# A change to a kernel

A Trainium2 kernel in Tile. Each change is traced through the code before it is run; then its result is given, and at the end why.

## The inputs

From the reference program:

~~~python
D_MODEL = 1024
BATCH = 1
SEQ = 1024
DEPTH = 1
N_MIXERS = 2
EPS = 1e-6
GDN_QK_HEADS = 8
GDN_V_HEADS = 16
GDN_HEAD_DIM = 128
GDN_CONV = 4
GDN_CHUNK = 64
GDN_QK_W = GDN_QK_HEADS * GDN_HEAD_DIM
GDN_V_W = GDN_V_HEADS * GDN_HEAD_DIM
GDN_CONV_W = 2 * GDN_QK_W + GDN_V_W
GDN_IN = GDN_CONV_W + GDN_V_W + 2 * GDN_V_HEADS
NSA_HEADS = 16
NSA_GROUPS = 4
NSA_HPG = NSA_HEADS // NSA_GROUPS
NSA_HEAD_DIM = 64
NSA_CMP_LEN = 32
NSA_CMP_STRIDE = 16
NSA_SLC_LEN = 64
NSA_TOP_K = 8
NSA_WINDOW = 512
NSA_QBLOCK = 128
NSA_Q_W = NSA_HEADS * NSA_HEAD_DIM
NSA_KV_W = NSA_GROUPS * NSA_HEAD_DIM
NSA_IN = 2 * NSA_Q_W + 6 * NSA_KV_W + 3 * NSA_HEADS
REL_BUCKETS = 32
REL_MAX_DIST = 128
NEG_INF = -1e30
kernel_name = 'hybrid_gdn_nsa_adaln'
_drawn_inputs = setup_inputs
def setup_inputs(seed: int = 0) -> dict:
    key = jax.random.key(seed)
    ks = jax.random.split(key, 20)
    n_a = (DEPTH + N_MIXERS - 1) // N_MIXERS
    n_b = DEPTH // N_MIXERS
    nrm = lambda k, shape, scale: jax.random.normal(k, shape, jnp.float32) * scale
    dt = jnp.exp(jax.random.uniform(ks[7], (n_a, GDN_V_HEADS), jnp.float32, math.log(1e-3), math.log(1e-1)))
    return {
        'x': nrm(ks[0], (BATCH, SEQ, D_MODEL), 1.0),
        'c': nrm(ks[1], (BATCH, D_MODEL), 1.0),
        'ada_w': nrm(ks[2], (DEPTH, D_MODEL, 3 * D_MODEL), D_MODEL ** -0.5),
        'ada_b': nrm(ks[3], (DEPTH, 3 * D_MODEL), 0.01),
        'norm_g': 1.0 + nrm(ks[4], (DEPTH, D_MODEL), 0.05),
        'gdn_w_in': nrm(ks[5], (n_a, D_MODEL, GDN_IN), D_MODEL ** -0.5),
        'gdn_conv_w': nrm(ks[6], (n_a, GDN_CONV, GDN_CONV_W), GDN_CONV ** -0.5),
        'gdn_a_log': jnp.log(jax.random.uniform(ks[8], (n_a, GDN_V_HEADS), jnp.float32, 1.0, 16.0)),
        'gdn_dt_bias': dt + jnp.log(-jnp.expm1(-dt)),
        'gdn_norm_w': 1.0 + nrm(ks[9], (n_a, GDN_HEAD_DIM), 0.05),
        'gdn_w_out': nrm(ks[10], (n_a, GDN_V_W, D_MODEL), GDN_V_W ** -0.5),
        'nsa_w_in': nrm(ks[11], (n_b, D_MODEL, NSA_IN), D_MODEL ** -0.5),
        'nsa_cmp_pos': nrm(ks[12], (n_b, 2, NSA_CMP_LEN, NSA_HEAD_DIM), 0.1),
        'nsa_cmp_w1': nrm(ks[13], (n_b, 2, NSA_CMP_LEN * NSA_HEAD_DIM, NSA_HEAD_DIM), (NSA_CMP_LEN * NSA_HEAD_DIM) ** -0.5),
        'nsa_cmp_w2': nrm(ks[14], (n_b, 2, NSA_HEAD_DIM, NSA_HEAD_DIM), NSA_HEAD_DIM ** -0.5),
        'nsa_w_out': nrm(ks[15], (n_b, NSA_Q_W, D_MODEL), NSA_Q_W ** -0.5),
        'rel_bias': nrm(ks[16], (REL_BUCKETS, NSA_HEADS), 0.5),
        'final_g': 1.0 + nrm(ks[17], (D_MODEL,), 0.05),
    }
def setup_inputs(seed=0):
    import zlib
    import numpy as np
    out = dict(_drawn_inputs(seed))
    spreads = {}
    factors = {'ada_b': 5.087}
    for name, (base, spread) in spreads.items():
        noise = np.random.default_rng([zlib.crc32(name.encode()), seed]).standard_normal(out[name].shape)
        drawn = base * np.exp(spread * noise) if base else spread * noise
        out[name] = jnp.asarray(drawn.astype(out[name].dtype))
    for name, factor in factors.items():
        out[name] = (out[name] * factor).astype(out[name].dtype)
    return out
~~~

## The kernel

This version passes the check below. Parts that the changes do not touch are left out, as marked.

~~~python
import itertools
from contextlib import ExitStack
import concourse.bass as bass
import concourse.tile as tile
from concourse import mybir
from concourse._compat import with_exitstack
from concourse.masks import make_identity
F32 = mybir.dt.float32
F32R = mybir.dt.float32r
BF16 = mybir.dt.bfloat16
AF = mybir.ActivationFunctionType
ALU = mybir.AluOpType
PSUM = bass.MemoryType.PSUM
DRAM = bass.MemoryType.DRAM
P = 128
EPS = 1e-6
NEG = -1e30
XB, WB = 8, 3
WA0 = 7
EV_ACT = (0, 1, 3, 5)
KV = (0, 0, 6, 6, 6, 6, 6, 7)
WARM = 14
PRE = (3, 5)
ND, ND0 = 3, 2
ZQ = (3, 2, 2, 2, 2, 2, 2, 1, 0)
RG = 1
LAG, ZB, WGB, OB = 3, 5, 2, 3
EARLY, NLAST = 4, 3
NE = 15
# ... lines 30 to 40 stand in the diff
        self.t0, self.end = t0, None
    def start(self):
        t = self.t0
        for a in self.after:
            if a.end is None:
                return None
            t = max(t, a.end + (LATS if a.eng == self.eng else LAT))
        return t
class Order:
    def __init__(self):
        self.now, self.table = 0, "silu"
        self.free = {"act": 0, "dve": 0, "pool": 0}
        self.queue = {"act": [], "dve": [], "pool": [], "sp": []}
        self.held = {}
    def put(self, eng, cost, fn, after=(), rank=1, table=None, holds=None):
        op = Op(eng, cost, fn, [a for a in after if a is not None], rank, table, self.now + LATE)
        self.queue[eng].append(op)
        if holds is not None:
            holds.append(op)
        return op
    def mark(self):
        op = Op()
        op.end = self.now
        return op
    def hold(self, tag, readers):
        ops = []
        self.held.setdefault(tag, []).append((ops, readers))
        return ops
    def avail(self, tag, bufs):
        left = [(o, n) for o, n in self.held.get(tag, []) if len(o) < n or any(not self.done(a) for a in o)]
        self.held[tag] = left
        return len(left) < bufs
    def done(self, *ops):
        return all(o is None or (o.end is not None and o.end + LATP <= self.now) for o in ops)
    def advance(self, upto):
        while True:
            best = None
            for eng, q in self.queue.items():
                if not q:
                    continue
                free = self.free.get(eng, 0)
                ready = [(max(t, free), op) for op in q[:80] if (t := op.start()) is not None]
# ... lines 83 to 86 left out
                if best is None or t < best[0]:
                    best = (t, eng, op)
            if best is None or best[0] > upto:
                return
            t, eng, op = best
            self.queue[eng].remove(op)
            op.fn()
            if op.table and op.table != self.table:
                t, self.table = t + TABLE, op.table
            op.end = t + op.cost
# ... lines 97 to 103 left out
def gdn_layer(ctx: ExitStack, tc: tile.TileContext, x, c, ada_w, ada_b, norm_g, w_in, conv_w, a_log, dt_bias,
              norm_w, w_out, final_g, out):
    nc = tc.nc
    B, T, D = x.shape
    KT = D // P
    NT = T // P
    HQ = 8
    HV = 16
    NTAP = conv_w.shape[1]
    TH = 512
    NHALF = T // TH
    NCT = 32
    Z0 = NCT * P
# ... lines 117 to 120 left out
    const = ctx.enter_context(tc.tile_pool(name="const", bufs=1))
    wpool = ctx.enter_context(tc.tile_pool(name="wpool", bufs=2))
# ... lines 123 to 133 left out
    nc.gpsimd.affine_select(triu, ones, pattern=[[1, P]], compare_op=ALU.is_ge, fill=0.0, base=0,
                            channel_multiplier=-1)
    mask = const.tile([P, P], F32, name="mask")
# ... lines 137 to 142 left out
    GS = [P, NT, HV]
    beta = const.tile(GS, F32, name="beta")
    ngc = const.tile(GS, F32, name="ngc")
# ... lines 146 to 153 left out
    def h_part(hf, part, dtype=F32R):
        name = f"h{hf}{part}"
        return hpool.tile([P, 4, TH], dtype, name=name, tag=name, bufs=1)
# ... lines 157 to 159 left out
        nc.gpsimd.tensor_tensor(lo, raw, hi.bitcast(F32), op=ALU.subtract)
    wv = w_in.rearrange("(k p) n -> p k n", p=P)
    ahead = {}
    def load_w(c0, m, pool, hi_tag="whi", lo_tag="wlo", bufs=2):
        if c0 in ahead:
            return ahead.pop(c0)
        hi = pool.tile([P, KT, P], F32R, name=hi_tag, tag=hi_tag, bufs=bufs)
        lo = pool.tile([P, KT, P], F32R, name=lo_tag, tag=lo_tag, bufs=bufs)
        for k4 in range(0, KT, 4):
            ks = slice(k4, k4 + 4)
            raw = wpool.tile([P, 4, P], F32, name="wraw", tag="wraw", bufs=3)
# ... lines 171 to 173 left out
    def project_k(w, m, half, ps, k):
        hi, lo = w
# ... lines 176 to 182 left out
        return pp.tile(list(shape), F32, name=tag, tag=tag, bufs=nbuf.get(tag, 1))
    p0 = ExitStack()
    q0 = p0.enter_context(tc.tile_pool(name="q0", bufs=1))
    rows = q0.tile([41, P], F32, name="rows")
# ... lines 187 to 235 left out
    def ada_slice(wa, accs, ks=range(KT), k0=0):
# ... lines 237 to 254 left out
    def modulate(i):
# ... lines 256 to 267 left out
        for hf in range(NHALF):
            s = slice(hf * TH, (hf + 1) * TH)
            nc.scalar.activation(xT[:, i, s], xT[:, i, s], AF.Identity, scale=scale_c[:, i:i + 1],
                                 bias=shift_c[:, i:i + 1])
# ... lines 272 to 279 left out
        for hf in range(NHALF):
# ... lines 281 to 285 left out
    def gates(ptb, held):
# ... lines 287 to 292 left out
        V = lambda fn, *after, cost=330: order.put("dve", cost, fn, after, rank=0)
        A = lambda fn, *after: order.put("act", 350, fn, after, table="exp")
        order.put("pool", 300, lambda: nc.gpsimd.tensor_tensor(below, ones, triu, op=ALU.subtract))
        h0 = order.put("act", 300, lambda: nc.scalar.copy(pba, ptb[:, :, 3 * HV:]), holds=held)
        h1 = order.put("act", 300, lambda: nc.scalar.copy(pbb, ptb[:, :, 2 * HV:3 * HV]), holds=held)
        h0 = V(lambda: nc.vector.tensor_tensor(pba, pba, ptb[:, :, HV:2 * HV], op=ALU.add), h0)
# ... lines 299 to 325 left out
        order.gc = order.put("sp", DMA, lambda: nc.sync.dma_start(out=gc_dram.rearrange("h n c -> (h n) c"), in_=grow),
                             (a,))
# ... lines 328 to 332 left out
        order.gate = (d, e, f, b)
# ... lines 334 to 340 left out
    def first_w(j, load=False):
        c0, m = first[j]
        if load:
            raw = q0.tile([P, D], F32, name="w0raw", tag="xt", bufs=XB)[:, :KT * m].rearrange("p (k n) -> p k n", n=m)
# ... lines 345 to 350 left out
    def first_lo(j):
        hi, lo = w0[j][:, :, 0], w0[j][:, :, 1]
        nc.vector.tensor_tensor(lo, raw0[j], hi.bitcast(F32), op=ALU.subtract)
# ... lines 354 to 364 left out
    with tc.manual_schedule(engines={nc.tensor.engine, nc.vector.engine, nc.scalar.engine, nc.gpsimd.engine}):
# ... lines 366 to 400 left out
        for i in range(KT):
# ... lines 402 to 410 left out
            for hf in range(NHALF):
                first_project(i, 2, hf)
            units += [(i, j, hf) for hf in range(NHALF) for j in range(2)]
            if i == 0:
# ... lines 415 to 417 left out
                nc.scalar.activation(nea, nea, AF.Exp)
            if i in PRE:
                c0 = (9, 1)[PRE.index(i)] * P
                ahead[c0] = load_w(c0, P, wpool)
# ... lines 422 to 425 left out
    cp = ctx.enter_context(tc.tile_pool(name="cp", bufs=2))
# ... lines 427 to 431 left out
    order = Order()
    order.table = "exp"
    act, vec, pool = (lambda fn, n, *after, **kw: order.put("act", AC.get(n, n), fn, after, **kw),
                      lambda fn, n, *after, **kw: order.put("dve", VC.get(n, n), fn, after, **kw),
                      lambda fn, n, *after, **kw: order.put("pool", n, fn, after, **kw))
    load = lambda fn, *after, **kw: order.put("sp", DMA, fn, after, **kw)
    done, free = order.done, lambda tag: order.avail(tag, nbuf.get(tag, 1))
    rings = {}
    def ring(tag, bufs):
        r = rings.setdefault(tag, [])
        r.append([])
        return (r[-bufs - 1] if len(r) > bufs else []), r[-1]
    class Conv:
        def __init__(self, ct):
            self.ct, self.prev = ct, None
        def __call__(self, ps, held, dst, before=(), tag="xb", bufs=2):
# ... lines 448 to 461 stand in the diff
                                                                     op1=ALU.add), 512, *d)]
            mine += d
            self.prev = xb, a
            return act(lambda: nc.scalar.activation(dst, dst, AF.Silu), 512, *d, table="silu")
    def new_kq():
        return [cp.tile([P, 2, TH], F32, name="kq", tag="kq", bufs=4) for _ in range(NHALF)]
    wq, wready = [], {}
    def loader():
        while True:
            yield lambda: bool(wq) and order.avail("w", 2)
            c0 = wq.pop(0)
            held = order.hold("w", 1)
            if c0 in ahead:
                wready[c0] = ahead.pop(c0), (), held
                continue
            hi = wpool.tile([P, KT, P], F32R, name="whi", tag="whi", bufs=2)
            lo = wpool.tile([P, KT, P], F32R, name="wlo", tag="wlo", bufs=2)
            ops = []
            for k4 in range(0, KT, 4):
                yield lambda: order.avail("wraw", 3)
                raw = wpool.tile([P, 4, P], F32, name="wraw", tag="wraw", bufs=3)
                r = order.hold("wraw", 1)
                ks = slice(k4, k4 + 4)
                d = load(lambda raw=raw, ks=ks, c0=c0: nc.sync.dma_start(out=raw, in_=wv[:, ks, c0:c0 + P]))
                a = act(lambda raw=raw, ks=ks, hi=hi: nc.scalar.copy(hi[:, ks], raw), 512, d, rank=2)
                ops.append(vec(lambda raw=raw, ks=ks, hi=hi, lo=lo: nc.vector.tensor_tensor(
                    lo[:, ks], raw, hi[:, ks].bitcast(F32), op=ALU.subtract), 720, a, rank=2, holds=r))
            wready[c0] = (hi, lo), ops, held
    def project(c0, half, last):
        yield lambda: c0 in wready and done(*wready[c0][1]) and free("pj")
        (hi, lo), _, held = wready[c0]
        ps, ph = bank("pj"), order.hold("pj", 1 if c0 >= Z0 else 2)
        for k in range(KT):
            for n, (a, b) in enumerate(((hi, h_hi), (hi, h_lo), (lo, h_hi))):
                nc.tensor.matmul(ps, lhsT=a[:, k], rhs=b[half][k // 4][:, k % 4], start=(k == 0 and n == 0),
                                 stop=(k == KT - 1 and n == 2))
                order.now += MM
                if k < KT - 1 or n < 2:
                    yield None
        if last:
            held.append(order.mark())
        return ps, ph
    def trans(readers):
        return bank("tr", (P, 4, P)), order.hold("tr", readers)
    class Group:
        def __init__(self, gi):
            self.kq, self.kqop = None, [[None, None] for _ in range(NHALF)]
            self.gated = [0, 0]
            self.passed = [Op() for _ in range(NHALF)]
            self.vop, self.ats, self.inverted = {}, None, [False, False]
            self.nop, self.TTop, self.normed, self.left = [], {}, False, None
        def gone(self):
            return self.left is not None and all(o.end is not None for o in self.left)
    def proj_kq(gi, G):
        G.kq = []
        old = Gs[gi - 2] if gi > 1 else None
        for j, ct in ((0, 8 + gi), (1, gi)):
            cv = Conv(ct)
            for hf in range(NHALF):
                if j == 0:
                    yield lambda: not old or done(old.passed[hf])
                    G.kq.append(cp.tile([P, 2, TH], F32, name="kq", tag="kq", bufs=4))
                ps, ph = yield from project(ct * P, hf, hf == NHALF - 1)
                G.kqop[hf][j] = cv(ps, ph, G.kq[hf][:, j], [old.passed[hf]] if old else [])
                yield None
    def norms(gi, G):
        G.em, G.ktok, G.rinv, G.oeps, G.brk, G.bkd, G.TT = [], [], [], [], [], [], []
        h0 = 2 * gi
        yield lambda: hasattr(order, "gate") and done(*order.gate, order.gc) and (gi < 2 or Gs[gi - 2].gone())
        em = cp.tile([P, 2, NT, P], F32, name="em", tag="em", bufs=2)
        d = load(lambda: nc.sync.dma_start(
            out=em.rearrange("p h n c -> p (h n c)"),
            in_=gc_dram[h0:h0 + 2].rearrange("h n c -> (h n c)")[None, :].to_broadcast([P, 2 * T])))
        d = order.put("sp", 2500, lambda: None, (d,))
        e = [vec(lambda n=n, h=h: nc.vector.scalar_tensor_tensor(
            em[:, h, n], em[:, h, n], ngc[:, n, h0 + h:h0 + h + 1], mask, op0=ALU.add, op1=ALU.add), 128, d, rank=2)
             for n in range(NT) for h in range(2)]
        G.emop = [[act(lambda x=em[:, h, n:n + 4]: nc.scalar.activation(x, x, AF.Exp), 512, *e[2 * n:2 * n + 8], rank=2,
                       table="exp") for h in range(2)] for n in range(0, NT, 4)]
        for hf in range(NHALF):
            yield from half_norms(h0, G, em, hf)
            yield None
        G.normed = True
    def half_norms(h0, G, em, hf):
        n0 = 4 * hf
        ssk = cp.tile([P, 4], F32, name="ssk", tag="ssk")
        ssq = cp.tile([P, 4], F32, name="ssq", tag="ssq")
        ktok = cp.tile([P, 4, P], F32, name="ktok", tag="ktok", bufs=4)
        yield lambda: G.kqop[hf][0] and done(G.kqop[hf][0]) and free("tr")
        pk, held = trans(5)
        for j in range(4):
            nc.tensor.transpose(pk[:, j], G.kq[hf][:, 0, j * P:(j + 1) * P], ident)
        order.now += TP
        kt = act(lambda: nc.scalar.copy(ktok, pk), 512, holds=held)
        k = [act(lambda j=j: nc.scalar.activation(pk[:, j], pk[:, j], AF.Square, accum_out=ssk[:, j:j + 1]), 282,
                 kt, holds=held) for j in range(4)]
        yield lambda: G.kqop[hf][1] and done(G.kqop[hf][1]) and free("tr")
        pq, held = trans(4)
        for j in range(4):
            nc.tensor.transpose(pq[:, j], G.kq[hf][:, 1, j * P:(j + 1) * P], ident)
        order.now += TP
        q = [act(lambda j=j: nc.scalar.activation(pq[:, j], pq[:, j], AF.Square, accum_out=ssq[:, j:j + 1]), 282,
                 holds=held) for j in range(4)]
# ... lines 565 to 568 left out
        d = vec(lambda: nc.vector.tensor_scalar_add(ssk, ssk, EPS), 150, *k)
        r = pool(lambda: nc.gpsimd.tensor_tensor(rinv, ssk, pos_half[:, :4], op=ALU.pow), 1000, d)
        d = vec(lambda: nc.vector.reciprocal(ssk, ssk), 180, r)
        o = vec(lambda: nc.vector.tensor_scalar(oeps, ssq, EPS, EPS * P, op0=ALU.add, op1=ALU.mult), 150, *q)
        b = vec(lambda n0=n0: nc.vector.tensor_tensor(
            brk, beta[:, n0:n0 + 4, h0:h0 + 2], ssk[:, :, None].to_broadcast([P, 4, 2]), op=ALU.mult), 170, d)
        f = vec(lambda n0=n0: nc.vector.tensor_tensor(bkd, brk, kdec[:, n0:n0 + 4, h0:h0 + 2], op=ALU.mult), 170, b)
        G.nop.append((kt, r, o, b, f))
        for have, new in ((G.em, em[:, :, n0:n0 + 4]), (G.ktok, ktok), (G.rinv, rinv), (G.oeps, oeps), (G.brk, brk),
                          (G.bkd, bkd)):
            have.append(new)
    def stage_a(gi, G):
        yield lambda: G.nop
        kq, ats, old = G.kq, [], Gs[gi - 1] if gi else None
        D1 = dram.tile([16, P, 32], F32, name="D1", tag="D1", bufs=2)
        D2 = dram.tile([16, 4, 16, 2, 32], F32, name="D2", tag="D2", bufs=2)
        G.emop2, st1 = [], []
        for hf in range(NHALF):
            yield lambda: len(G.nop) > hf
            em, brk = G.em[hf], G.brk[hf]
            at, ops = None, []
            for j in range(4):
                js = slice(j * P, (j + 1) * P)
                yield lambda: len(G.nop) > hf and done(*G.emop[hf], G.nop[hf][3]) and free("tr") and (not old or not old.ats or old.inverted[hf])
                at = at or cp.tile([P, 8, P], F32, name="at", tag="at", bufs=2)
# ... lines 594 to 596 left out
                a = [vec(lambda h=h, j=j, pg2=pg2, at=at, em=em, brk=brk: nc.vector.scalar_tensor_tensor(
                    at[:, 2 * j + h], pg2[:, 0], brk[:, j, h:h + 1], em[:, h, j], op0=ALU.mult, op1=ALU.mult), 128,
                         holds=held) for h in range(2)]
# ... lines 600 to 626 left out
        G.d2 = [load(lambda p=p: nc.sync.dma_start(out=D2[:, :, :, p, :].rearrange("u b m i -> (u b) m i"),
                                                   in_=tb[64 * p:64 * p + 64]), *d) for p in range(2)]
        G.ats, G.D2, G.inverted = ats, D2, [False, False]
        yield from levels(gi, G, 0)
        yield from levels(gi, G, 1)
    def levels(gi, G, hf):
        TT = TTs[(2 * gi + hf) % 3]
        at = G.ats[hf]
# ... lines 635 to 646 left out
        pa, held = trans(2)
# ... lines 648 to 657 left out
        yield lambda: done(*n) and free("tr")
        px, held = trans(3)
# ... lines 660 to 664 left out
        order.now += 700
        x = [vec(lambda: nc.vector.transpose(TE[32:64, :, 0:32], px[0:32, :, :32]), 440, rank=0, holds=held)]
        x += [vec(lambda: nc.vector.tensor_copy(tt[0:32, :, 32:64], px[0:32, :, :32]), 400, x[0], rank=0, holds=held),
              vec(lambda: nc.vector.tensor_copy(tt[64:96, :, 96:128], px[64:96, :, :32]), 400, x[0], rank=0, holds=held)]
        yield lambda: done(x[0]) and free("tr")
        pb, held = trans(1)
# ... lines 671 to 673 left out
        order.now += 800
        pn2 = cp.tile([P, 8, 64], F32, name="pn2", tag="pn2", bufs=1)
        m = act(lambda: nc.scalar.mul(pn2[64:128], pb[64:128], -1.0), 590, rank=0, holds=held)
        yield lambda: done(m, *x) and free("tr")
        pc, held = trans(1)
# ... lines 679 to 681 left out
        order.now += 800
        G.TTop[hf] = vec(lambda: nc.vector.tensor_copy(tt[0:64, :, 64:128], pc[0:64]), 620, rank=0, holds=held)
        G.inverted[hf] = True
        yield None
    def values(gi, G, more):
        G.vtok = []
        def turn(vT, h, hf, over):
            pv, held = trans(1)
            for j in range(4):
                nc.tensor.transpose(pv[:, j], vT[:, j * P:(j + 1) * P], ident)
            order.now += TP
            over.end = order.now
            G.vop[hf, h] = vec(lambda: nc.vector.tensor_tensor(
# ... lines 695 to 704 stand in the diff
                    ps, ph = yield from project(ct * P, hf, hf == NHALF - 1)
                    yield lambda: len(waiting) < VB
                    vT = cp.tile([P, TH], F32, name="vT", tag="vT", bufs=VB)
                    old, mine = ring("vT", VB)
# ... lines 709 to 714 stand in the diff
        waiting = []
        source = itertools.chain(tiles(), more or [])
        end = object()
        y = next(source, end)
        while y is not end:
            if ready():
                turn(*waiting.pop(0)[1:])
                yield None
            elif y is None:
                yield None
                y = next(source, end)
            else:
                yield lambda: y() or ready()
                if y():
                    y = next(source, end)
# ... lines 730 to 733 left out
    def out_gate(head, G):
        for hf in range(NHALF):
            ps, ph = yield from project(Z0 + head * P, hf, hf == NHALF - 1)
            yield lambda: order.avail("sz", 2)
            sz, held = cp.tile([P, TH], F32, name="sz", tag="sz"), order.hold("sz", 1)
            def store(hf=hf, sz=sz):
                nc.sync.dma_start(out=z_dram[head, :, hf * TH:(hf + 1) * TH], in_=sz)
                G.gated[hf] += 1
            load(store, act(lambda ps=ps, sz=sz: nc.scalar.activation(sz, ps, AF.Silu), 512, rank=0, table="silu",
                            holds=ph), holds=held)
            yield None
    late, zs = [], {}
    def fetch():
        for G, gi, n, *_ in late:
            if (gi, n) not in zs and len(zs) < ZB and G.gated[n // 4] == 2:
                z = cp.tile([P, 2, P], F32, name="z", tag="z", bufs=ZB)
                zs[gi, n] = z, load(lambda z=z, n=n, h=2 * gi: nc.sync.dma_start(
                    out=z, in_=z_dram[h:h + 2, :, n * P:(n + 1) * P].rearrange("h e t -> e h t")))
    def finish():
        G, gi, n, o, op = late.pop(0)
        pot, held = bank("pot", (P, 2, P)), order.hold("pot", 1)
# ... lines 755 to 770 left out
    def scan(gi, G):
        h0 = 2 * gi
# ... lines 773 to 793 left out
        for n in range(NT):
# ... lines 795 to 802 left out
            if n > 0:
# ... lines 804 to 810 left out
                if n < NT - 1:
                    sg = cp.tile([P, 2, P], F32, name="sg", tag="sg", bufs=1)
                    sgo = pool(lambda n=n, sg=sg: nc.gpsimd.tensor_tensor(
                        sg, st, gle[:, n, hs, None].to_broadcast([P, 2, P]), op=ALU.mult), 800, rank=0)
            else:
                r, ro = vtok[:, 0], []
            yield lambda: hf in G.TTop and done(*ro, G.TTop[hf], G.nop[hf][4], *G.emop2) and free("oq")
# ... lines 818 to 824 left out
            order.now += 2 * M2
            if n < NT - 1:
                vd = cp.tile([P, 2, P], F32, name="vd", tag="vd")
                vdo = vec(lambda pts=pts, vd=vd, bkd=bkd, j=j: nc.vector.tensor_tensor(
                    vd, pts, bkd[:, j, :, None].to_broadcast([P, 2, P]), op=ALU.mult), 256, rank=-1)
            vo = [act(lambda h=h, pts=pts, vh=vh, brk=brk, j=j: nc.scalar.mul(vh[:, h], pts[:, h], brk[:, j, h:h + 1]),
                      128, rank=0) for h in range(2)]
            oo = []
            if n > 0:
                nc.tensor.matmul(po[:, 0], lhsT=kq[:, 1, js], rhs=st, start=True, stop=True)
                order.now += M4
                oo = [act(lambda h=h, po=po, o=o, n=n: nc.scalar.mul(o[:, h], po[:, 0, h],
                                                                    egc[:, n, h0 + h:h0 + h + 1]), 128,
                          holds=held) for h in range(2)]
            if j == 3:
                G.passed[hf].end = order.now
            if n < NT - 1:
                yield lambda: done(vdo)
                nc.tensor.matmul(pks[:, 1], lhsT=G.ktok[hf][:, j], rhs=vd, start=True, stop=True)
                order.now += M4
                if n == 0:
                    sto = act(lambda pks=pks: nc.scalar.copy(st, pks[:, 1]), 256, rank=-1)
                else:
                    sto = vec(lambda pks=pks, sg=sg: nc.vector.tensor_tensor(st, sg, pks[:, 1], op=ALU.add), 256, sgo,
                              rank=-1)
            pend = (n, po, vh, vo, o, oo, held)
            yield lambda: done(*vo)
        second(*pend)
        G.left = [op for q in order.queue.values() for op in q]
        yield None
    never = Op()
    def residual_gate():
        yield lambda: Gs[RG - 1].left is not None
        gate_c = const.tile([P, KT], F32, name="gate_c")
        last = None
        for i in range(KT):
            accs = cp.tile([P, 2, P], F32, name="accg", tag="accg", bufs=1)
            for k4 in range(0, KT, 4):
                wa = cp.tile([P, 4, P], F32, name="wag", tag="wag", bufs=WGB)
                old, mine = ring("wag", WGB)
                d = load(lambda wa=wa, k4=k4, i=i: nc.sync.dma_start(out=wa, in_=av[:, k4:k4 + 4, 2, i]), *old)
                for k in range(k4, k4 + 4):
# ... lines 867 to 869 left out
                    else:
                        f = lambda a=a, wa=wa, k=k, k4=k4: nc.vector.scalar_tensor_tensor(
                            a, wa[:, k - k4], cols[:, k:k + 1], a, op0=ALU.mult, op1=ALU.add)
                    d = vec(f, 128, d, *([last] if k < 2 else []), rank=3)
                mine.append(d)
            d = vec(lambda accs=accs: nc.vector.tensor_tensor(accs[:, 0], accs[:, 0], accs[:, 1], op=ALU.add), 128, d,
                    rank=3)
            yield lambda: done(d) and free("tr")
            pg, held = trans(1)
            nc.tensor.matmul(pg[:, 0, 0:1], lhsT=accs[:, 0], rhs=ones[:, 0:1], start=True, stop=True)
            order.now += M2
            last = vec(lambda pg=pg, i=i: nc.vector.tensor_tensor(gate_c[:, i:i + 1], pg[:, 0, 0:1],
                                                                 cols[:, 32 + i:33 + i], op=ALU.add), 170, holds=held)
        yield lambda: done(last) and free("tr")
        pg, held = trans(1)
        nc.tensor.transpose(pg[:KT, 1], gate_c, ident)
        order.now += M2
        gate_r = cp.tile([KT, P], F32, name="gate_r", tag="accg", bufs=1)
        d = act(lambda: nc.scalar.copy(gate_r, pg[:KT, 1]), 250, holds=held)
        order.resid = load(lambda: nc.sync.dma_start(out=gate_dram, in_=gate_r), d)
        yield None
    def load_wo(kt, hf, hl):
        whi, wlo = hl
        raw = wpool.tile([P, TH], F32, name="woraw", tag="wraw", bufs=3)
# ... lines 894 to 897 left out
    def load_wo2(kt):
        hl = [wpool.tile([P, D], F32R, name=n, tag=t, bufs=2) for n, t in (("wohi", "whi"), ("wolo", "wlo"))]
        ww = []
        for hf in range(2):
            s = slice(hf * TH, (hf + 1) * TH)
            raw = wpool.tile([P, TH], F32, name="woraw", tag="wraw", bufs=3)
            nc.sync.dma_start(out=raw, in_=w_out[kt * P:(kt + 1) * P, s])
            split(raw, hl[0][:, s], hl[1][:, s])
            ww.append((hl[0][:, s], hl[1][:, s]))
        return ww
    def load_g(kt, tg, hl, pool=cp, tag="vT", bufs=2):
        src = pool.tile([P, TH], F32, name="gsrc", tag=tag, bufs=bufs)
        nc.sync.dma_start(out=src, in_=o_dram[kt, :, tg * TH:(tg + 1) * TH])
        ghi, glo = hl
        nc.scalar.copy(ghi, src)
        nc.vector.tensor_tensor(glo, src, ghi.bitcast(F32), op=ALU.subtract)
        return ghi, glo
    def out_product(acc, t, gw, ww, first, last):
        (ghi, glo), (whi, wlo) = gw, ww
        ts = slice(t * P, (t + 1) * P)
        for n, (a, b) in enumerate(((ghi, whi), (ghi, wlo), (glo, whi))):
            nc.tensor.matmul(acc, lhsT=a[:, ts], rhs=b, start=(first and n == 0), stop=(last and n == 2))
    wos, gos, rows32 = [], [], []
    rows_of = lambda tg, t: slice((tg * 4 + t) * P, (tg * 4 + t + 1) * P)
    xrs = {}
    def gated_add(acc, yt, tg, t, hf):
        s = slice(hf * TH, (hf + 1) * TH)
        nc.vector.tensor_tensor(yt[:, s], acc, gate_b[:, s], op=ALU.mult)
        nc.vector.tensor_tensor(yt[:, s], yt[:, s], xrs[tg, t][:, s], op=ALU.add)
    def x_rows(tg):
        if tg == 0:
            ts = rows32[2:]
        else:
            ts = [cp.tile([P, D], F32, name="xr", tag="kq", bufs=4) for _ in range(2)]
            both = cp.tile([P, 2, D], F32, name="xr2", tag="em", bufs=2)
            ts += [both[:, 0], both[:, 1]]
        for t in range(4):
            nc.sync.dma_start(out=ts[t], in_=x[rows_of(tg, t), :])
# ... lines 936 to 952 stand in the diff
            held = order.hold("sz", 1)
            ghi, glo = gos[kt]
            d = load(lambda: nc.sync.dma_start(out=src, in_=o_dram[kt, :, tg * TH:(tg + 1) * TH]))
            a = act(lambda: nc.scalar.copy(ghi, src), 512, d, last, rank=0)
            gop[tg, kt] = vec(lambda: nc.vector.tensor_tensor(glo, src, ghi.bitcast(F32), op=ALU.subtract), 512, a,
                              rank=0, holds=held)
        def w(kt, hf):
            whi, wlo = wset[hf][kt]
            raw = wpool.tile([P, TH], F32, name="woraw", tag="wraw", bufs=3)
            held = order.hold("wraw", 1)
            d = load(lambda: nc.sync.dma_start(out=raw, in_=w_out[kt * P:(kt + 1) * P, hf * TH:(hf + 1) * TH]))
            a = act(lambda: nc.scalar.copy(whi, raw), 512, d, last, rank=0)
            lo = lambda e: e.tensor_tensor(wlo, raw, whi.bitcast(F32), op=ALU.subtract)
# ... lines 966 to 978 stand in the diff
                g(kt, tg)
                if tg == 0:
# ... lines 981 to 1006 stand in the diff
                        out_product(acc, t, gos[kt], wset[hf][kt], kt == 0, kt == EARLY - 1)
                        order.now += 3 * 227
                        if kt < EARLY - 1:
                            yield None
                    s = slice(hf * TH, (hf + 1) * TH)
                    tmp = cp.tile([P, TH], F32, name="tmp", tag="xb")
                    old, mine = ring("xb", 2)
                    d = vec(lambda acc=acc, s=s, tmp=tmp: nc.vector.tensor_tensor(tmp, acc, rows32[0][:, s], op=ALU.mult),
                            512, *old, xop["gate"], rank=0, holds=held)
                    xr = xrs[tg, t]
                    mine.append(pool(lambda xr=xr, s=s, tmp=tmp: nc.gpsimd.tensor_tensor(xr[:, s], xr[:, s], tmp,
                                                                                        op=ALU.add), 1290, d, xop[tg, t]))
                    if tg == 0 and n == 3 and t == 1:
                        order.early0 = True
                    yield None
    class Run:
        def __init__(self, gen):
            self.gen, self.wait, self.over = gen, None, False
        def step(self):
            if self.over or self.wait and not self.wait():
                return False
            try:
                self.wait = next(self.gen)
            except StopIteration:
                self.over = True
            return True
    def drive(runs, must):
        idle = 0
        while not all(r.over for r in must):
            order.advance(order.now)
            if any(r.step() for r in runs):
                idle = 0
            else:
# ... lines 1040 to 1046 stand in the diff
    rows = []
    for gi in range(-1, HQ):
        heads, zheads = zheads[:ZQ[gi + 1]], zheads[ZQ[gi + 1]:]
        tiles = [16 + 2 * (gi + 1) + h for h in range(2)] if gi + 1 < HQ else []
        pair = [8 + gi + 2, gi + 2] if gi + 2 < HQ else []
        zc = [Z0 + h * P for h in heads]
        wq += ([c * P for c in pair + tiles] + zc) if gi < 0 else zc + [c * P for c in tiles + pair]
    with tc.manual_schedule(engines=ORDERED(nc)):
        order.now = 2500
        held = order.hold("tr", 4)
        streams0 = gates(ptb0, held)
        Gs[0].kq = new_kq()
        for j, ct in ((0, 8), (1, 0)):
            cv = Conv(ct)
            for hf in range(NHALF):
                Gs[0].kqop[hf][j] = cv(acc0[j][hf], order.hold("pj", 2) if j == 0 else [], Gs[0].kq[hf][:, j],
                                       tag="vtok", bufs=3)
        chain = itertools.chain.from_iterable
        def done_projecting():
            order.projecting = False
            yield None
        def others(gi):
            if gi + 1 < HQ and gi > 0:
                yield proj_kq(gi + 1, Gs[gi + 1])
            yield from itertools.islice(zgates, sum(ZQ[:2]) if gi == 0 else ZQ[gi + 1])
            if gi == HQ - 1:
                yield done_projecting()
        zgates = iter(zgates)
        scans = Run(chain(scan(gi, G) for gi, G in enumerate(Gs)))
        finishing, last = Run(outputs()), Run(early())
        drive([Run(loader()), Run(early_loads()), Run(streams0), scans, finishing,
               Run(chain(stage_a(gi, G) for gi, G in enumerate(Gs))), Run(chain(norms(gi, G) for gi, G in enumerate(Gs))),
               Run(residual_gate()),
               Run(chain([proj_kq(1, Gs[1])] + [values(gi, G, chain(others(gi))) for gi, G in enumerate(Gs)])), last],
# ... lines 1081 to 1087 stand in the diff
    for tg in range(2):
        acc = [[bank(banks[2 * t + hf]) for hf in range(2)] for t in range(4)]
        for kt in range(EARLY, HV - NLAST):
            ww = load_wo2(kt)
            gw = load_g(kt, tg, [cp.tile([P, TH], F32R, name=n, tag=t, bufs=b)
                                 for n, t, b in (("ghi", "ktok", 4), ("glo", "vtok", 3))])
            for t in range(4):
                for hf in range(2):
                    out_product(acc[t][hf], t, gw, ww[hf], kt == EARLY, False)
        if wlast is None:
            wos += [[cp.tile([P, TH], F32R, name=n, tag=t, bufs=b)
                        for n, t, b in (("wohi", "sz", 2), ("wolo", ("pn2", "tb")[hf], 1))] for hf in range(1)]
            wlast = [[load_wo(kt, hf, wos[2 * i + hf]) for hf in range(2)] for i, kt in enumerate(last)]
        glast = [load_g(kt, tg, gos[i]) for i, kt in enumerate(last)]
        def finish(rs, yt, ss, end):
            nc.vector.tensor_scalar(ss[:, 0:1], ss[:, 0:1], ss[:, 1:2], EPS, op0=ALU.add, op1=ALU.add)
            nc.gpsimd.tensor_tensor(ss[:, 0:1], ss[:, 0:1], neg_half[:, :1], op=ALU.pow)
            for hf in range(2):
                s = slice(hf * TH, (hf + 1) * TH)
                if end:
                    nc.vector.scalar_tensor_tensor(yt[:, s], yt[:, s], ss[:, 0:1], fg[:, s], op0=ALU.mult,
                                                   op1=ALU.mult)
                else:
                    nc.scalar.mul(yt[:, s], yt[:, s], ss[:, 0:1])
                    nc.gpsimd.tensor_tensor(yt[:, s], yt[:, s], fg[:, s], op=ALU.mult)
                nc.sync.dma_start(out=out[0, rs, s], in_=yt[:, s])
        with tc.manual_schedule(engines={nc.vector.engine}):
            for t in range(4):
                if tg == 0:
                    yt = cp.tile([P, D], F32, name="yt", tag=("at", "at", "ua", "at")[t], bufs=(2, 2, 1, 2)[t])
# ... lines 1118 to 1120 left out
                xr = xrs[tg, t]
                for hf in range(2):
                    for i, kt in enumerate(last):
# ... lines 1124 to 1130 left out
def kernel(**inputs):
# ... lines 1132 to 1136 left out
    for name in _INS:
        a = np.ascontiguousarray(inputs[name])
        arrays[f"in_{name}"] = a
        args.append(nc.dram_tensor(f"in_{name}", a.shape, mybir.dt.from_np(a.dtype), kind="ExternalInput").ap())
    args.append(nc.dram_tensor("out_0", inputs["x"].shape, F32, kind="ExternalOutput").ap())
# ... lines 1142 to 1145 left out
~~~

## The check

Each version is built for the chip and then run in the instruction-level simulator with its race detector on. The run must end, and the outputs must be finite and agree with the reference within bounds. A version can fail by a data race, a semaphore race, a deadlock, NaN or inf, wrong values, a read of memory that it has not written, or a refusal by the build. The simulator fills memory that was never written with NaN and refuses most reads of bytes that still belong to an earlier tile. Tile gives a tile its slot at its first write; tiles of one tag take their slots in the order in which the code first writes them, while other ready work may be reordered; a deadlock over slots is found when the kernel is built. The race detector takes semaphore waits and drains, with what follows from them, as order. Queue order serves between TensorE's matmuls and transposes, except in the row-tile case below; on another engine it does not order a compute instruction's write after an earlier compute instruction's read, whatever the distance. It also counts as data races, when nothing orders them, two engines on one PSUM bank and 32-partition quadrant, reads included; two matmuls from different row tiles of one tiling mode into one bank and quadrant; and two Pool instructions in which different Q7 cores both read or both write the same 16 partitions, the cores being counted from each operand's start partition. A wait on an engine's compute instruction covers its earlier compute instructions. Most reads of SBUF or PSUM bytes last written under another tensor's name are refused, padding included.

## Change 1, to the kernel above

~~~diff
--- before.py
+++ after.py
@@ -30,11 +30,11 @@
 VB = 2
 ORDERED = lambda nc: {nc.tensor.engine, nc.vector.engine, nc.scalar.engine, nc.gpsimd.engine, nc.sync.engine}
 MM, M4, M2, TP = 231, 430, 218, 436
-LATS, LAT, LATP, LATE = 50, 200, 300, 380
+LATS, LAT, LATP, LATE = 50, 200, 360, 380
 DMA = 2800
 TABLE = 1283
-AC = {512: 560, 256: 400, 128: 250}
-VC = {512: 750, 256: 360, 128: 280}
+AC = {512: 590, 256: 430, 128: 300}
+VC = {512: 755, 256: 385, 128: 300}
 class Op:
     def __init__(self, eng=None, cost=0, fn=None, after=(), rank=1, table=None, t0=0):
         self.eng, self.cost, self.fn, self.after, self.rank, self.table = eng, cost, fn, after, rank, table
@@ -448,14 +448,14 @@
             xb = cp.tile([P, TH + NTAP - 1], F32, name="xb", tag=tag, bufs=bufs)
             old, mine = ring(tag, bufs)
             if self.prev is None:
-                o = pool(lambda: nc.gpsimd.memset(xb[:, 0:NTAP - 1], 0.0), 110, *old)
+                o = vec(lambda: nc.vector.memset(xb[:, 0:NTAP - 1], 0.0), 100, *old, rank=0)
             else:
                 px, op = self.prev
                 o = vec(lambda: nc.vector.tensor_copy(xb[:, 0:NTAP - 1], px[:, TH:]), 150, op, *old, rank=0)
                 rings[tag][-2].append(o)
             a = act(lambda: nc.scalar.copy(xb[:, NTAP - 1:], ps), 512, *old, rank=0, holds=held)
             tp = taps[:, :, self.ct:self.ct + 1]
-            d = act(lambda: nc.scalar.mul(dst, ps, tp[:, NTAP - 1]), 580, *before, rank=0, holds=held)
+            d = act(lambda: nc.scalar.mul(dst, ps, tp[:, NTAP - 1]), 640, *before, rank=0, holds=held)
             d = [d, a, o]
             for j in range(NTAP - 1):
                 d = [vec(lambda j=j: nc.vector.scalar_tensor_tensor(dst, xb[:, j:j + TH], tp[:, j], dst, op0=ALU.mult,
@@ -695,10 +695,12 @@
                 G.vtok[hf][:, :, h], pv, G.rinv[hf][:, :, None].to_broadcast([P, 4, P]), op=ALU.mult), 620,
                 G.nop[hf][1], rank=0, holds=held)
         def tiles():
-            for h in range(2):
-                ct = 16 + 2 * gi + h
-                cv = Conv(ct)
-                for hf in range(NHALF):
+            cvs = [Conv(16 + 2 * gi + h) for h in range(2)]
+            places = [(h, hf) for h in range(2) for hf in range(NHALF)]
+            if gi == HQ - 1:
+                places = [(h, hf) for hf in range(NHALF) for h in range(2)]
+            for h, hf in places:
+                    ct, cv = 16 + 2 * gi + h, cvs[h]
                     if h == 0:
                         yield lambda: 2 * gi + hf < 3 or done(Gs[gi - 2 + hf].passed[1 - hf])
                         G.vtok.append(cp.tile([P, 4, 2, P], F32, name="vtok", tag="vtok", bufs=3))
@@ -709,6 +711,7 @@
                     over = Op()
                     mine.append(over)
                     waiting.append((cv(ps, ph, vT, old), vT, h, hf, over))
+                    order.halves += gi == HQ - 1
                     yield None
         def ready():
             return waiting and done(waiting[0][0]) and len(G.nop) > waiting[0][3] and free("tr")
@@ -936,17 +939,12 @@
             xrs[tg, t] = ts[t]
     wset, wop, gop, xop = [[], []], {}, {}, {}
     def early_loads():
-        yield lambda: not order.projecting
+        yield lambda: order.halves == 2
         t0 = [h_part(0, n) for n in ("hia", "hib", "loa", "lob")]
         for kt in range(4):
             wos.append((t0[0][:, kt], t0[1][:, kt]))
             gos.append((t0[2][:, kt], t0[3][:, kt]))
-        t1 = h_part(1, "hia")
-        wos.append((t1[:, 0], t1[:, 1]))
-        gos.append((t1[:, 2], t1[:, 3]))
-        for n in ("hib", "loa", "lob"):
-            t1 = h_part(1, n, F32)
-            rows32.extend(t1[:, i:i + 2].rearrange("p a b -> p (a b)") for i in (0, 2))
+        wset[0] = wos[:EARLY]
         last = order.mark()
         def g(kt, tg):
             src = cp.tile([P, TH], F32, name="gsrc", tag="sz", bufs=2)
@@ -966,13 +964,7 @@
             wop[hf, kt] = (vec(lambda: lo(nc.vector), 512, a, holds=held) if kt % 2 else
                            pool(lambda: lo(nc.gpsimd), 1290, a, rank=0, holds=held))
         for tg in range(2):
-            if tg == 0:
-                wset[0] = wos[:EARLY]
-                for i in range(EARLY // 2):
-                    hi, lo = [wpool.tile([P, 2, TH], F32R, name=n, tag=t, bufs=2)
-                              for n, t in (("wohi", "whi"), ("wolo", "wlo"))]
-                    wset[1] += [(hi[:, n], lo[:, n]) for n in range(2)]
-            else:
+            if tg:
                 yield lambda: order.early0 and Gs[HQ - 2].gone()
             for kt in range(EARLY):
                 yield lambda: order.avail("sz", 2)
@@ -981,26 +973,38 @@
                     yield lambda: order.avail("wraw", 3)
                     w(kt, 0)
             if tg == 0:
+                yield lambda: not order.projecting
+                last = order.mark()
+                t1 = h_part(1, "hia")
+                wos.append((t1[:, 0], t1[:, 1]))
+                gos.append((t1[:, 2], t1[:, 3]))
+                for n in ("hib", "loa", "lob"):
+                    t1 = h_part(1, n, F32)
+                    rows32.extend(t1[:, i:i + 2].rearrange("p a b -> p (a b)") for i in (0, 2))
                 xop["gate"] = load(lambda: nc.sync.dma_start(
                     out=rows32[0], in_=gate_dram.rearrange("k p -> (k p)")[None, :].to_broadcast([P, D])), last)
+                for i in range(EARLY // 2):
+                    hi, lo = [wpool.tile([P, 2, TH], F32R, name=n, tag=t, bufs=2)
+                              for n, t in (("wohi", "whi"), ("wolo", "wlo"))]
+                    wset[1] += [(hi[:, n], lo[:, n]) for n in range(2)]
                 ts = rows32[2:]
             else:
                 ts = [cp.tile([P, D], F32, name="xr", tag="kq", bufs=4) for _ in range(2)]
                 both = cp.tile([P, 2, D], F32, name="xr2", tag="em", bufs=2)
                 ts += [both[:, 0], both[:, 1]]
             for t in range(4):
+                if tg == 0:
+                    yield lambda: order.avail("wraw", 3)
+                    w(t, 1)
                 xop[tg, t] = load(lambda t=t, tg=tg, ts=ts: nc.sync.dma_start(out=ts[t], in_=x[rows_of(tg, t), :]), last)
                 xrs[tg, t] = ts[t]
-            if tg == 0:
-                for kt in range(EARLY):
-                    yield lambda: order.avail("wraw", 3)
-                    w(kt, 1)
+        xop["g"] = load(lambda: nc.sync.dma_start(out=rows32[1], in_=final_g[None, :].to_broadcast([P, D])), last)
     def early():
         for tg in range(2):
             for n in range(4):
                 hf = (0, 0, 1, 1)[n] ^ tg
                 for t in ((0, 1), (2, 3), (2, 3), (0, 1))[n]:
-                    yield lambda: free("pj") and (tg, 0) in gop and (hf, 0) in wop
+                    yield lambda: free("pj") and (tg, 0) in gop and (hf, 0) in wop and (tg, t) in xop
                     acc, held = bank("pj"), order.hold("pj", 1)
                     for kt in range(EARLY):
                         yield lambda: (tg, kt) in gop and (hf, kt) in wop and done(gop[tg, kt], wop[hf, kt])
@@ -1040,7 +1044,7 @@
                 order.now += 50
                 idle += 1
                 assert idle < 20000, [r.gen for r in must if not r.over]
-    order.projecting, order.early0 = True, False
+    order.projecting, order.early0, order.halves = True, False, 0
     Gs = [Group(gi) for gi in range(HQ)]
     zgates = [out_gate(head, Gs[head // 2]) for head in range(HV)]
     zheads = list(range(HV))
@@ -1081,7 +1085,6 @@
               [scans, finishing, last])
         order.flush()
     gate_b, fg = rows32[:2]
-    nc.sync.dma_start(out=fg, in_=final_g[None, :].to_broadcast([P, D]))
     banks = ["pj", "pj", "tr", "tr", "ks", "oq", "ts", "pot"]
     last = range(HV - NLAST, HV)
     wlast = None
~~~

### Trace

**Step 1, the hunks in order.**
- Constants: LATP, AC and VC change. They feed only the `Order` model, so they set emission order.
- `Conv`: the memset of `xb[:, 0:NTAP - 1]` moves from Pool to DVE at rank 0; the cost of `nc.scalar.mul` changes. Tag "xb", bufs 2.
- `tiles()`: two `Conv` objects exist at once. For gi == 7 the order becomes (0,0), (1,0), (0,1), (1,1). Tags "w", "xb", "vT", "vtok".
- `order.halves` counts the last group's tiles.
- `early_loads`: starts at `order.halves == 2`; only the h0 tiles are retaken at first. The h1 tiles, the `whi`/`wlo` tiles and `w(t, 1)` wait for `not order.projecting`. The final_g load into `rows32[1]` moves in.
- `early`: one more condition, `(tg, t) in xop`.
- The old `fg` DMA is removed and `order.halves` starts at 0.

**Step 2, constants.** `done` uses `o.end + LATP <= self.now`, and the costs move `op.end`. These steer which instruction is emitted next. Tile still derives semaphores from accesses, so a new cost alone removes no wait.

**Step 3, the memset.** `nc.vector.memset(xb[:, 0:NTAP - 1], 0.0)` writes 3 fp32 columns of SBUF, legal for VectorE. The readers are DVE `scalar_tensor_tensor` instructions that wait on `o` through `d = [d, a, o]`. The neighbouring ACT copy writes columns 3 onward, so the two ranges are disjoint. Closed.

**Step 4, is `halves == 2` too early to retake the h0 tiles?** ZQ gives 5 gates in `others(0)`, 2 each in `others(1)` to `others(5)`, and 1 in `others(6)`: 5 + 10 + 1 = 16. ZQ[8] is 0, so gi 7 has no gate. `proj_kq(7)` lies in `others(6)`. Hence the last half-0 projections are (0,0) and (1,0) of gi 7, and the count reaches 2 after both. Later `project` calls read `b[1]` only. The ACT copies into the new h0 tiles are emitted after those matmuls, and Tile makes them wait. Closed.

**Step 5, can the equality be missed?** `any(r.step() for r in runs)` stops at the first run that steps. `early_loads` stands second, before the values chain, so it is tested before halves can become 3. Closed.

**Step 6, weights.** In the last group, channels 30 and 31 are both open. `order.avail("w", 2)` allows two holds, and each hold ends with `last` at hf 1. The two are the last entries of `wq`, so no third load is needed. The `whi`/`wlo` tiles for `wset[1]` come only after projecting. Closed.

**Step 7, the `xb` tiles in the new order.** The call is `cv(ps, ph, vT, old)`, so `tag="xb", bufs=2`. Each call of `Conv` makes one tile.
- Old order, any group: A0 (h 0, hf 0), A1 (h 0, hf 1), B0, B1. A1 reads the tail of A0 through `px, op = self.prev`, and A0 and A1 fill the two slots. B0 then takes the slot of A0, whose last reader came before.
- New order, gi 7: A0, B0, A1, B1. A0 and B0 fill the two slots. Then the call for A1 makes a third tile and emits `nc.vector.tensor_copy(xb[:, 0:NTAP - 1], px[:, TH:])`, where `px` is A0 and `xb` is A1.

Does anything save A0's tail elsewhere? `self.prev = xb, a` holds the tile itself, and no copy is made. A0 must therefore live until this instruction has read it, while the same instruction writes A1.

**Step 8, the ring bookkeeping.** For A1, `ring("xb", 2)` gives `r[-bufs - 1]`, which is `r[-3]`, the list of A0. So `old` consists of A0's tap operations, and A1 is meant to take A0's slot. Then `rings[tag][-2].append(o)` adds the tail copy to the list just before A1. In the old order that was A0's; now it is B0's. The bookkeeping thus never holds A1 back for the read of A0. Even if it did, `o` would wait on itself.

**Step 9, could another slot serve?** B0 occupies the other slot, and its tail is read by the copy that belongs to B1. B1 is first written after A1 in code order, so B0 cannot free itself first. Three live tiles are needed (A0, B0, A1) and two slots exist. `tmp` of `early` also uses "xb", but later.

**Step 10, how it shows.** A1 gets its slot at its first write, either the DVE tail copy or the ACT `nc.scalar.copy(xb[:, NTAP - 1:], ps)`.
- Tail copy first: it needs A0's release, and the release needs every accessor of A0, this copy included. The instruction waits on itself.
- ACT copy first: it waits for A0's release, which needs the tail copy. The tail copy writes A1, which has no slot until the ACT copy runs.

Both orders give a cycle. It is one over slots, so it is found at build time. Had the slot been handed over without that release, the tail copy would read bytes that are no longer A0's; that is the lesser alternative.

**Step 11, `vT` and `vtok`.** `len(waiting) < VB` with `ring("vT", VB)` stays first in, first out. `G.vtok` is appended at (0,0) and (0,1), so index hf exists for h 1. Closed.

**Step 12, early loads.** `wset[0] = wos[:EARLY]` finds the 4 entries from t0, and `gos` holds 4 as well. `sz` has no further gate users. Heads 0 to 3 of `o_dram` come from groups 0 and 1, while values(7) already waits for `Gs[5].passed[1]`. `rows32` gets 6 entries; `rows32[2:]` gives four.

**Step 13, final_g.** `xop["g"]` is queued in the same step as `xop[1, 3]`, because the tg 1 loop has no yield there. `early` needs `(1, 3) in xop` before it ends, and `order.flush()` follows. `fg` has a writer. Closed.

**Step 14, weighing.** Emission order, h0 reuse, weights and row loads hold. The interleaved last group needs three `xb` tiles from two slots, with the third first written by an instruction chain that must still read the first. This arises on every schedule. The forecast is a slot deadlock found at build, with a read of a replaced tile as the weaker alternative.

Verdict before the run: it deadlocks (chance of passing: 6 in 100).

### Result

The version deadlocked.

~~~text
DeadlockException: Deadlock detected!
Tile xb_9159 (needed by I-9167, InstTensorCopy from kernel.py::454) is waiting for a slot of tag 'xb' (without tag= or offset=, a tile's tag is its name) of pool 'cp' (bufs=2); all of that tag's slots are held by xb_8724, xb_9032.
If the tiles on a line above must be live at the same time, raise bufs= for their tag or give some of them another tag.
  line 1145, in kernel: with tile.TileContext(nc) as tc:
~~~

## Trying a fix

Steps 7 to 10 found this fault. The message's InstTensorCopy I-9167 at line 454 is the tail copy of step 10: xb_9159 is A1, and holders xb_8724 and xb_9032 are A0 and B0, filling bufs=2. The repair must preserve each tail outside "xb".

~~~diff
--- before.py
+++ after.py
@@ -452,6 +452,7 @@
             else:
                 px, op = self.prev
-                o = vec(lambda: nc.vector.tensor_copy(xb[:, 0:NTAP - 1], px[:, TH:]), 150, op, *old, rank=0)
-                rings[tag][-2].append(o)
+                o = vec(lambda: nc.vector.tensor_copy(xb[:, 0:NTAP - 1], px), 150, op, *old, rank=0)
+                if self.ct < NCT - 2:
+                    rings[tag][-2].append(o)
             a = act(lambda: nc.scalar.copy(xb[:, NTAP - 1:], ps), 512, *old, rank=0, holds=held)
             tp = taps[:, :, self.ct:self.ct + 1]
@@ -462,5 +463,11 @@
                                                                      op1=ALU.add), 512, *d)]
             mine += d
-            self.prev = xb, a
+            if self.ct >= NCT - 2 and self.prev is None:
+                tail = cp.tile([P, NTAP - 1], F32, name="tail", tag="tail", bufs=2)
+                t = vec(lambda: nc.vector.tensor_copy(tail, xb[:, TH:]), 150, a, rank=0)
+                mine.append(t)
+                self.prev = tail, t
+            else:
+                self.prev = xb[:, TH:], a
             return act(lambda: nc.scalar.activation(dst, dst, AF.Silu), 512, *d, table="silu")
     def new_kq():
~~~

Only channels 30 and 31, those of the interleaved group, save three columns each in a "tail" tile, and the save joins the ring list. A1 and B1 then wait only for finished users of A0 and B0, so two "xb" slots suffice. The two tail tiles never recycle a slot. The risks are SBUF space for them, small as they are, and a fault in the moved early loads that the deadlock hid. Neither looks likely. Chance of passing: 74 in 100.

The patched version passed the check.

The run confirms that the slot deadlock is gone and that the moved early loads pass; the patched version was not run on a chip. The patch cures the fault and keeps the interleaved halves. It gives up two small "tail" slots and adds a DVE copy for each of channels 30 and 31. No run shows that skipping `rings[tag][-2].append(o)` for these channels is needed. The sentence that the repair must preserve each tail outside "xb" is too strict: the message also names a larger `bufs=` for the tag.

## Why change 1 failed

The deciding rule, one slot per live tile of a tag, comes from the message. A slot is released only after all accessors of its tile, so an instruction that first writes a new tile cannot take the slot of a tile that it still reads. Before the change one Conv finished both halves before the next began, so two slots sufficed.

On a chip. The build stops while the instructions are being ordered, so no program exists and nothing reaches a chip.

The trace in hindsight. The forecast was right, and for the real cause: step 7 found the three live tiles, and steps 9 and 10 closed the cycle. Two claims in step 8 are false. The list `old` does not consist of all of A0's tap operations: `mine += d` stands after the loop, so the list holds only the last tap, which follows the others. The other is "Even if it did, `o` would wait on itself". `vec(..., op, *old, rank=0)` unpacks `old` before `o` is appended, so `o` would not be in its own list; the later ACT copy, which unpacks `old` afterwards, would wait for it. The slot finding rests on neither. The result settles two doubts: the tail copy is the instruction that waits for the slot, and the read of a replaced tile kept as an alternative in steps 10 and 14 did not occur. The count of 16 gates in step 4 holds when recounted. The patched version passes with two "xb" slots once the tails are saved elsewhere, which bears out steps 7 and 9.

To carry over. When a loop order change interleaves two producers that each keep their previous tile for the next call, count against `bufs` the tiles of that tag that must be live when the new one is first written: the new one itself, and each older one that this very instruction, or one that must come after it, still reads.
